# A change to a kernel

A Trainium2 kernel in raw Bass. Each change is traced through the code before it is run; then its result is given, and at the end why.

## The inputs

From the reference program:

~~~python
D_MODEL = 1024
BATCH = 1
SEQ = 256
DEPTH = 2
DEC_BATCH = 8
DEC_SEQ = 8
PAST_LEN = 2048
PAGE_SIZE = 128
GM_WIDTH = 1024
GM_GROUPS = 4
GM_GROUP_DIM = GM_WIDTH // GM_GROUPS
GM_CHUNK = 128
HG_HEADS = 8
HG_DK = 128
HG_DV = 128
HG_WIDTH = HG_HEADS * HG_DK
HG_CHUNK = 64
D_FF = 2816
N_EXPERTS = 8
TOP_K = 2
D_FF_EXPERT = 2816
N_DENSE = (DEPTH + 1) // 2
N_MOE = DEPTH // 2
IN_COLS = 2 * GM_WIDTH + 4 * HG_WIDTH + 2 * D_MODEL
EPS = 1e-6
kernel_name = "hybrid_gmlp_hgrn2_decoder_step"
_drawn_inputs = setup_inputs
def setup_inputs(seed: int = 0) -> dict:
    key = jax.random.key(seed)
    ks = jax.random.split(key, 40)
    nrm = lambda k, shape, s: jax.random.normal(k, shape, jnp.float32) * s
    d = D_MODEL
    return {
        "x_prompt": nrm(ks[0], (BATCH, SEQ, d), 1.0),
        "x_sample": nrm(ks[1], (DEC_BATCH, DEC_SEQ, d), 1.0),
        "c_prompt": nrm(ks[2], (BATCH, d), 1.0),
        "c_sample": nrm(ks[3], (DEC_BATCH, d), 1.0),
        "state_hgrn": nrm(ks[4], (DEPTH, DEC_BATCH, HG_HEADS, HG_DK, HG_DV), 0.5),
        "w_in": nrm(ks[5], (DEPTH, d, IN_COLS), d ** -0.5),
        "gm_ln_w": 1.0 + nrm(ks[6], (DEPTH, GM_WIDTH), 0.02),
        "gm_ln_b": nrm(ks[7], (DEPTH, GM_WIDTH), 0.02),
        "gm_ws": nrm(ks[8], (DEPTH, GM_GROUPS, GM_CHUNK, GM_CHUNK), GM_CHUNK ** -0.5),
        "gm_bs": 1.0 + nrm(ks[9], (DEPTH, GM_GROUPS, GM_CHUNK), 0.02),
        "hg_lb_raw": nrm(ks[10], (DEPTH, HG_WIDTH), 0.5),
        "hg_norm_w": 1.0 + nrm(ks[11], (DEPTH, HG_DV), 0.02),
        "w_branch_a": nrm(ks[12], (DEPTH, GM_WIDTH, d), GM_WIDTH ** -0.5),
        "w_branch_b": nrm(ks[13], (DEPTH, HG_WIDTH, d), HG_WIDTH ** -0.5),
        "w_out": nrm(ks[14], (DEPTH, d, d), d ** -0.5),
        "w_ada": nrm(ks[15], (DEPTH, d, 6 * d), 0.5 * d ** -0.5),
        "b_ada": nrm(ks[16], (DEPTH, 6 * d), 0.02),
        "norm_pre_mix": 1.0 + nrm(ks[17], (DEPTH, d), 0.02),
        "norm_post_mix": 1.0 + nrm(ks[18], (DEPTH, d), 0.02),
        "norm_pre_ffn": 1.0 + nrm(ks[19], (DEPTH, d), 0.02),
        "norm_post_ffn": 1.0 + nrm(ks[20], (DEPTH, d), 0.02),
        "w_ffn_gate": nrm(ks[21], (N_DENSE, d, D_FF), d ** -0.5),
        "w_ffn_up": nrm(ks[22], (N_DENSE, d, D_FF), d ** -0.5),
        "w_ffn_down": nrm(ks[23], (N_DENSE, D_FF, d), D_FF ** -0.5),
        "w_router": nrm(ks[24], (N_MOE, d, N_EXPERTS), d ** -0.5),
        "b_router": nrm(ks[25], (N_MOE, N_EXPERTS), 0.01),
        "w_exp_gate": nrm(ks[26], (N_MOE, N_EXPERTS, d, D_FF_EXPERT), d ** -0.5),
        "w_exp_up": nrm(ks[27], (N_MOE, N_EXPERTS, d, D_FF_EXPERT), d ** -0.5),
        "w_exp_down": nrm(ks[28], (N_MOE, N_EXPERTS, D_FF_EXPERT, d), D_FF_EXPERT ** -0.5),
    }
def setup_inputs(seed=0):
    import zlib
    import numpy as np
    out = dict(_drawn_inputs(seed))
    spreads = {}
    factors = {'gm_ln_w': 7.736,
     'gm_ln_b': 8.885,
     'gm_bs': 10.394,
     'hg_norm_w': 3.793,
     'norm_post_mix': 2.731,
     'norm_post_ffn': 3.095,
     'b_router': 2.852}
    for name, (base, spread) in spreads.items():
        noise = np.random.default_rng([zlib.crc32(name.encode()), seed]).standard_normal(out[name].shape)
        drawn = base * np.exp(spread * noise) if base else spread * noise
        out[name] = __import__('jax').numpy.asarray(drawn.astype(out[name].dtype))
    for name, factor in factors.items():
        out[name] = (out[name] * factor).astype(out[name].dtype)
    return out
~~~

## The kernel

This version passes the check below. Parts that the changes do not touch are left out, as marked.

~~~python
from contextlib import ExitStack
import numpy as np
import concourse.bass as bass
from concourse import mybir
F32 = mybir.dt.float32
F32R = mybir.dt.float32r
I32 = mybir.dt.int32
U8 = mybir.dt.uint8
U32 = mybir.dt.uint32
ALU = mybir.AluOpType
ACT = mybir.ActivationFunctionType
AX = mybir.AxisListType
P = 128
D = 1024
KD = D // P
TP = 256
NS, LS = 8, 8
TS = NS * LS
T = TP + TS
SEQS = 1 + NS
# ... lines 21 to 51 left out
assert JAUX % 2 == 0
# ... lines 53 to 55 left out
GROUP_BANKS = [(0, 1, 2, 3), (6, 7, 2, 3), (0, 1, 6, 7)]
# ... lines 57 to 64 left out
RIDES = {("ga", 0): [(0, "o", 0), (9, "norm", 0)],
         ("ga", 1): [(0, "o", 1), (4, "within", 0), (9, "norm", 1)],
         ("ga", 2): [(0, "o", 2), (4, "read", 0), (9, "norm", 2), (10, "step", 0), (12, "step", 1)],
         ("ga", 3): [(0, "o", 3), (4, "read", 1), (9, "norm", 3), (10, "step", 2), (12, "step", 3)],
         ("gb", 0): [(0, "read", 2), (4, "step", 4), (6, "step", 5), (8, "read", 3), (12, "step", 6), (14, "step", 7)],
         ("gb", 1): [(0, "read", 4), (4, "step", 8), (6, "step", 9), (8, "read", 5), (12, "step", 10), (14, "step", 11)],
         ("gb", 2): [(0, "read", 6), (4, "read", 7), (8, "spread", 0), (9, "spread", 1), (10, "step", 12), (12, "step", 13),
                     (14, "spread", 2), (15, "spread", 3)],
         ("gb", 3): [(1, "norm", 4), (6, "step", 14), (10, "step", 15)]}
# ... lines 74 to 76 left out
LASTS = {"o": 4, "within": 4, "read": 4, "step": 2, "norm": 1, "spread": 1}
# ... lines 78 to 91 left out
def weight_units():
# ... lines 93 to 108 left out
    assert not left
# ... lines 110 to 116 left out
C_ID, C_IOTA, C_TRI, C_UPPER, C_SEQ, C_IOTA8, C_N = 0, 128, 256, 384, 512, 520, 528
def constants():
    c = np.zeros((P, C_N), np.float32)
    i = np.arange(P)
    c[:, C_ID:C_ID + P] = np.eye(P)
# ... lines 122 to 124 left out
    c[:TS, C_SEQ:C_SEQ + NS] = i[:TS, None] // LS == np.arange(NS)[None, :]
# ... lines 126 to 137 left out
class Seen:
# ... lines 139 to 147 left out
    def step(self, ins, sem):
        ins.then_inc(sem, 1)
        self.next(sem)
def build(nc, a, out):
    ctx = ExitStack()
    with ctx:
        sems = {}
        def sem(name):
            if name not in sems:
                sems[name] = ctx.enter_context(nc.semaphore(name))
            return sems[name]
        low = (nc.sbuf_base + 31) // 32 * 32
        def at(name, shape, dt, offset):
            return nc.alloc_sbuf_tensor_at(name, shape, dt, offset=low + offset, align_bytes=16)
        RING = 0
        O_X = 73728
# ... lines 164 to 170 left out
        O_V = O_I + 12288
        O_A = O_V + 12288
        O_M = O_A + 10240
# ... lines 174 to 183 left out
        X = at("x", [P, KD, T], F32, O_X)
# ... lines 185 to 212 left out
        SA = at("sa", [P, KD, T], F32, O_A)
        BA = at("ba", [P, 1280], F32, O_A)
        BB = at("bb", [P, 640], F32, O_A + 5120)
# ... lines 216 to 238 left out
        SPARE = at("spare", [P, 1], F32, O_R + 2304)
        R0 = O_R + 320
        LG = at("lg", [P, TT, NE], F32, R0)
        TOPV = at("topv", [P, TT, 8], F32, R0 + 96)
        TOPI = at("topi", [P, TT, 8], U32, R0 + 192)
        TOPF = at("topf", [P, TT, 2], F32, R0 + 288)
        S1 = at("s1", [P, TT, NE], F32, R0 + 320)
        S2 = at("s2", [P, TT, NE], F32, R0 + 416)
        SEL = at("sel", [P, TT, NE], F32, R0 + 512)
        WT = at("wt", [P, TT, NE], F32, R0 + 608)
        PR = at("pr", [P, TT, 4], F32, R0 + 704)
        POS = at("pos", [P, TT, NE], F32, R0 + 768)
        CNT = at("cnt", [P, 8, NE], F32, R0 + 864)
        POSJ = at("posj", [P, TT, JOBS + 1], F32, R0 + 1184)
        WJ = at("wj", [P, TT, JOBS + 1], F32, R0 + 1376)
        OH = at("oh", [P, 3, NE], F32, R0 + 1568)
        JT = at("jt", [P, TT, NE], F32, R0 + 1696)
        XI = at("xi", [1, 8], I32, R0 + 1824)
        XF = at("xf", [P, 8], F32, R0 + 1856)
        o = O_M
        CF = at("cf", [P, C_N], F32, o)
        CSF = at("csf", [P, KD, SEQS], F32, o + 7952)
        SUM = at("sum", [P, ADA_N], F32, o + 8240)
# ... lines 262 to 268 stand in the diff
        RST = at("rst", [P, 512], F32, o + 8416)
        KM = at("km", [P, HEADS, P], F32, o + 8416)
        WSTR = at("wstr", [P, G4, P], F32, o + 16096)
        RSTD = at("rstd", [P, 512], F32, o + 10464)
        AM = at("am", [P, KD, SEQS], F32, o + 12512)
        LB = at("lb", [P, DEPTH, KD], F32, o + 12800)
        OML = at("oml", [P, DEPTH, KD], F32, o + 12864)
        LT = at("lt", [P, 3, KD], F32, o + 12928)
        BP = at("bp", [P, HEADS, 2], F32, o + 13024)
        BS = at("bs", [P, HEADS, NS], F32, o + 13088)
        BN = at("bn", [P, TT, 12], F32, o + 13344)
# ... lines 280 to 286 stand in the diff
        for l in range(DEPTH):
            for p in PARTS:
                src = {"A": a["w_branch_a"], "B": a["w_branch_b"], "O": a["w_out"]}.get(p, a["w_in"])
                wide[l, p] = (src[l].rearrange("(k p) n -> p k n", p=P), COL.get(p, 0))
        ada_src = [a["w_ada"][l].rearrange("(k p) n -> p k n", p=P) for l in range(DEPTH)]
        gate_src = a["w_ffn_gate"][0].rearrange("(k p) n -> p k n", p=P)
        up_src = a["w_ffn_up"][0].rearrange("(k p) n -> p k n", p=P)
        down_src = a["w_ffn_down"][0].rearrange("(k p) n -> p k n", p=P)
        raw_in = [sem(f"raw_in{n}") for n in range(RAW_UNITS)]
        hi_made, lo_made = sem("hi_made"), sem("lo_made")
        unit_used = sem("unit_used")
        psum_out = sem("psum_out")
        ada_made, rows_out, turned = sem("ada_made"), sem("rows_out"), sem("turned")
        aux_in, aux_out = sem("aux_in"), sem("aux_out")
        sq_made, sq_used, ms_made, std_made = sem("sq_made"), sem("sq_used"), sem("ms_made"), sem("std_made")
        dve_step = sem("dve_step")
        x_ready = sem("x_ready")
        operand = sem("operand")
        m_raw = [sem(f"m_raw{n}") for n in range(RAW_RING)]
        m_hi, m_lo, m_used = sem("m_hi"), sem("m_lo"), sem("m_used")
        gate_out, prod_made, y_made = sem("gate_out"), sem("prod_made"), sem("y_made")
        m_aux_in, m_aux_out, p_made, gt_hi = sem("m_aux_in"), sem("m_aux_out"), sem("p_made"), sem("gt_hi")
# ... lines 309 to 328 left out
        def _(sp):
# ... lines 330 to 367 left out
            def load_job(job, e, first=False):
# ... lines 369 to 371 left out
                for n in range(PAIRS):
                    if not (first and n < RAW_RING):
                        sp.wait_ge(m_used, job * PAIRS + (n - RAW_RING + 1))
                    for j in range(2):
# ... lines 376 to 381 left out
                        sp.dma_start(MRAW[:, n % RAW_RING, 2 * w * j:2 * w * (j + 1)].unsqueeze(1),
# ... lines 383 to 399 left out
        def _(dve):
# ... lines 401 to 413 left out
            def modulation(q, n, src):
                V.tensor_tensor(MOD[:, 2 * q:2 * q + 2 * n, :], src,
                                VEC[:, 0, 2 * q:2 * q + 2 * n].unsqueeze(2).broadcast_to([P, 2 * n, SEQS]), ALU.add)\
# ... lines 417 to 432 left out
            def st(ins):
                see.step(ins, dve_step)
# ... lines 435 to 437 left out
            def stats_dve(n, size, tiles, rows=P):
                nsq[0] += tiles
                dve.wait_ge(sq_used, nsq[0])
                V.tensor_scalar(RST[0:rows, 0:n], PS[0:rows, 6, 0:n], 1.0 / size, EPS, ALU.mult, ALU.add)\
                    .then_inc(ms_made, 1)
                see.next(std_made)
                see.step(V.reciprocal(RSTD[0:rows, 0:n], RST[0:rows, 0:n]), dve_step if rows == P else sem("heads_rstd"))
            def seq(m):
                return m[:, :, 1:SEQS].unsqueeze(3).broadcast_to([P, m.shape[1], NS, LS])
            def samples(t):
                return t[:, :, TP:T].rearrange("p k (s t) -> p k s t", s=NS)
            def over_k(rb, n):
                return rb.unsqueeze(1).broadcast_to([P, n, rb.shape[1]])
            def pre_norm_dve(l, w, sh, sc, parts, with_stats=True, lows=None):
# ... lines 452 to 454 left out
                st(V.scalar_tensor_tensor(AM[:, :, :], MOD[:, sc:sc + KD, :], 1.0,
                                          VEC[:, 1, w + 8 * l:w + 8 * l + 8].unsqueeze(2).broadcast_to([P, KD, SEQS]),
                                          ALU.add, ALU.mult))
# ... lines 458 to 460 left out
                st(V.tensor_tensor(samples(ht), samples(X), seq(AM), ALU.mult))
# ... lines 462 to 466 left out
                def half(h):
                    ks = slice(4 * h, 4 * h + 4)
                    st(V.tensor_tensor(ht[:, ks, TP:T], ht[:, ks, TP:T], over_k(rb[:, TP:T], 4), ALU.mult))
                    see.step(V.tensor_tensor(samples(ht[:, ks]), samples(ht[:, ks]),
                                             seq(MOD[:, sh + 4 * h:sh + 4 * h + 4, :]), ALU.add), sem("hs_made"))
# ... lines 472 to 476 left out
                def low(d):
                    dve.wait_ge(sem("xr_made"), made[d])
                    see.next(sem("h_hi"))
                    V.scalar_tensor_tensor(v3(parts[1])[:, d, 0:TP], ht[:, d, 0:TP], MOD[:, sh + d, 0:1],
                                           v3(parts[0])[:, d, 0:TP].bitcast(F32), ALU.add, ALU.subtract)\
                        .then_inc(operand, 1)
                made = []
                for d in range(KD):
                    if d % 4 == 0:
                        half(d // 4)
                    made.append(see.note(V.scalar_tensor_tensor(ht[:, d, 0:TP], X[:, d, 0:TP], AM[:, d, 0:1],
# ... lines 488 to 490 left out
                    if d:
                        low(d - 1)
                    if d % 4 == 0:
                        low_samples(d // 4)
                if parts is not None:
                    low(KD - 1)
                mark["hs"] = see.n[id(sem("hs_made"))]
            def gate_dve(l, w, g):
                dve.wait_ge(ada_made, (g + KD) // 2)
                see.step(V.tensor_tensor(AM[:, :, :], MOD[:, g:g + KD, :],
                                         VEC[:, 1, w + 8 * l:w + 8 * l + 8].unsqueeze(2).broadcast_to([P, KD, SEQS]),
# ... lines 502 to 511 left out
                gated_samples(k)
            def post_norm_dve(c=None):
                stats_dve(T, D, KD)
                made = []
                for q in range(5):
                    s, p = slice(2 * q, 2 * q + 2), slice(2 * q - 2, 2 * q)
                    if q == 3 and c is not None:
                        dve.wait_ge(psum_out, c + 1)
                        dve.wait_ge(dve_step, gated_samples(3))
                    if q < 4:
                        made.append(see.note(V.tensor_tensor(SA[:, s, :], SA[:, s, :], over_k(RSTD[:, 0:T], 2),
                                                             ALU.mult), dve_step))
                    if q:
                        dve.wait_ge(dve_step, made[q - 1])
                        V.tensor_tensor(X[:, p, :], X[:, p, :], SA[:, p, :], ALU.add).then_inc(x_ready, 2)
                        see.n[id(x_ready)] = see.n.get(id(x_ready), 0) + 2
            b = aux()
            cs = PS[:, b, 0:P].rearrange("p (k t) -> p k t", k=KD)[:, :, 0:SEQS]
            see.step(V.tensor_copy(CSF[:, :, :], cs), sem("csf_made"))
            see.step(V.memset(CS[:, :, :, SEQS:ADA_N].bitcast(F32), 0.0), sem("cs_made"))
            see.step(V.tensor_copy(CS[:, :, 0, 0:SEQS], cs), sem("cs_made"))
            V.tensor_tensor(CS[:, :, 1, 0:SEQS], cs, CS[:, :, 0, 0:SEQS].bitcast(F32), ALU.subtract).then_inc(aux_out, 1)
# ... lines 534 to 539 stand in the diff
                if k < 4:
                    t, h = k // 2, k % 2
                    V.tensor_copy(X[:, 4 * h:4 * h + 4, t * P:(t + 1) * P],
                                  PS[:, b, :].rearrange("p (k t) -> p k t", k=4)).then_inc(aux_out, 1)
                else:
                    V.tensor_copy(X[:, :, TP:T], PS[:, b, :].rearrange("p (k t) -> p k t", k=KD)).then_inc(aux_out, 1)
            dve.wait_ge(aux_out, 6)
            b = aux()
            V.tensor_copy(VEC[:, 0, 0:96], PS[:, b, 0:96])
            V.tensor_copy(VEC[:, 1, 0:82], PS[:, b, P:P + 82]).then_inc(aux_out, 1)
            dve.wait_ge(aux_out, 7)
            lb0, lb1 = VEC[:, 1, 64:72], VEC[:, 1, 72:80]
            st(V.tensor_tensor(LT[:, 2, :], lb0, lb1, ALU.max))
            V.tensor_tensor(LT[:, 0:2, :], VEC[:, 1, 64:80].rearrange("p (l k) -> p l k", l=2),
                            LT[:, 2:3, :].broadcast_to([P, 2, KD]), ALU.subtract).then_inc(sem("lb_shifted"), 1)
            def first_modulation(i):
                see.next(turned)
                modulation(FIRST_PAIRS[i], 1,
                           PS[:, 4 + i % 2, 0:32].rearrange("p (t n) -> p t n", t=2)[:, :, 0:SEQS])
                dve.wait_ge(ada_made, i + 1)
            lo_until(6)
            first_modulation(0)
# ... lines 562 to 566 left out
            st(V.scalar_tensor_tensor(AM[:, :, :], MOD[:, KD:2 * KD, :], 1.0,
                                      VEC[:, 1, 0:KD].unsqueeze(2).broadcast_to([P, KD, SEQS]), ALU.add, ALU.mult))
            st(V.tensor_tensor(samples(HT), samples(X), seq(AM), ALU.mult))
            st(V.tensor_tensor(HT[:, :, TP:T], HT[:, :, TP:T],
                               RSTD[:, TP:T].unsqueeze(1).broadcast_to([P, KD, TS]), ALU.mult))
            for d in range(KD):
                see.note(V.scalar_tensor_tensor(HT[:, d, 0:TP], X[:, d, 0:TP], AM[:, d, 0:1], RSTD[:, 0:TP],
                                                ALU.mult, ALU.mult), sem("xr_made"))
            dve.wait_ge(sem("xr_made"), KD)
            for i in range(4):
                first_modulation(4 + i)
                ks = slice(2 * i, 2 * i + 2)
                shift = MOD[:, ks, 1:SEQS].unsqueeze(3).broadcast_to([P, 2, NS, LS])
                see.step(V.tensor_tensor(samples(HT[:, ks]), samples(HT[:, ks]), shift, ALU.add), sem("hs_made"))
                see.next(sem("h_hi"))
                V.tensor_tensor(v3(H1L)[:, ks, TP:T], HT[:, ks, TP:T], v3(H1H)[:, ks, TP:T].bitcast(F32), ALU.subtract)
                for d in range(2 * i, 2 * i + 2):
                    see.next(sem("h_hi"))
                    V.scalar_tensor_tensor(v3(H1L)[:, d, 0:TP], HT[:, d, 0:TP], MOD[:, d, 0:1],
                                           v3(H1H)[:, d, 0:TP].bitcast(F32), ALU.add, ALU.subtract).then_inc(operand, 1)
# ... lines 587 to 589 left out
            st(V.tensor_tensor(LT[:, 2, :], LT[:, 0, :], LT[:, 1, :], ALU.add))
            st(V.reciprocal(LT[:, 2, :], LT[:, 2, :]))
            st(V.tensor_tensor(LT[:, 0:2, :], LT[:, 0:2, :], LT[:, 2:3, :].broadcast_to([P, 2, KD]), ALU.mult))
            st(V.tensor_tensor(LT[:, 1, :], LT[:, 0, :], LT[:, 1, :], ALU.add))
            st(V.tensor_tensor(LB[:, :, :], LT[:, 0:2, :], LT[:, 0:1, :].broadcast_to([P, 2, KD]), ALU.subtract))
            st(V.tensor_scalar(OML[:, :, :], LB[:, :, :], -1.0, 1.0, ALU.mult, ALU.add))
            lo_until(ADA_FIRST + HI_UNITS)
            for l in range(DEPTH):
# ... lines 598 to 605 left out
                for h in range(HEADS):
                    V.tensor_scalar(FG[:, h, :], FG[:, h, :], OML[:, l, h:h + 1], LB[:, l, h:h + 1], ALU.mult, ALU.add)
# ... lines 608 to 612 left out
                def scores(level, units):
                    for k in range(units):
                        b = aux()
                        if k < 4:
                            src = PS[:, b, :].rearrange("p (h t) -> p h t", h=4)
                            dst = SC[:, k * 512:(k + 1) * 512].rearrange("p (h t) -> p h t", h=4)
                            m = CM[:, level:level + 1, :].broadcast_to([P, 4, P])
                        else:
                            src = PS[0:TS, b, :].rearrange("p (h t) -> p h t", h=8)
                            dst = SC[0:TS, 2048:2560].rearrange("p (h t) -> p h t", h=8)
                            m = CM[0:TS, level:level + 1, 0:TS].broadcast_to([TS, 8, TS])
                        V.copy_predicated(dst, m, src).then_inc(aux_out, 1)
                        dve.wait_ge(aux_out, x[0])
                def level_scores(n):
                    m = LEVELS[n]
                    for k in range(2):
                        b = aux()
                        src = PS[:, b, :].rearrange("p (h t b i) -> p t h b i", h=4, t=2, i=m)
                        for t in range(2):
# ... lines 632 to 634 left out
                            ins = V.copy_predicated(dst[:, :, :, 1 - t],
                                                    cm.unsqueeze(1).broadcast_to([P, 4, P // (2 * m), m]), src[:, t])
                        ins.then_inc(aux_out, 1)
                        dve.wait_ge(aux_out, x[0])
                    if m < LS:
# ... lines 640 to 643 left out
                        V.copy_predicated(dst[:, :, :, 1], cm.unsqueeze(1).broadcast_to([TS, 8, TS // (2 * m), m]),
                                          src[:, :, :, 1]).then_inc(aux_out, 1)
                        dve.wait_ge(aux_out, x[0])
                def level(n):
                    m = LEVELS[n]
                    toks = T if m < LS else TP
# ... lines 650 to 656 left out
                    for c0, size, first in ((0, P, 0), (P, P, 1), (TP, TS, 0))[:3 if m < LS else 2]:
# ... lines 658 to 661 left out
                        for t5, half in ((q5, 1 - first), (k5, first)):
                            ins = V.tensor_tensor(t5[:, :, :, half, :], t5[:, :, :, half, :],
                                                  c5[:, :, :, 1 - half].unsqueeze(3).broadcast_to(shape), ALU.mult)
                    st(ins)
                    if m == LS // 2:
                        p4 = cur[:, 0:HEADS * (T // m)].rearrange("p (h b two) -> p h b two", h=HEADS, two=2)
                        V.tensor_tensor(BS[:, :, :], p4[:, :, TP // LS:, 0], p4[:, :, TP // LS:, 1], ALU.mult)
                        p4 = p4[:, :, 0:TP // LS, :]
                        nbo = TP // LS
# ... lines 671 to 683 left out
                for k in range(4):
# ... lines 685 to 689 left out
                        level_scores(k - 1)
                    after(c)
                    if k == 0:
                        see.step(V.tensor_tensor(QQ[:, :, :], QQ[:, :, :], FG[:, :, :], ALU.mult), sem("level_made"))
                    else:
                        level(k - 1)
                def v_rows(op):
                    for t in range(TT):
                        n = P if t < 2 else TS
                        ins = op(t, n)
                    return ins
                for k in range(4):
                    c = BASE[l, "i"] + k
                    after(c)
                    if k == 0:
                        dve.wait_ge(psum_out, BASE[l, "v"] + 4)
                        for h in range(2):
                            ins = v_rows(lambda t, n: V.bn_stats(BN[0:n, t, 6 * h:6 * h + 6],
                                                                 VT[0:n, t, 512 * h:512 * h + 512]))
                        st(ins)
                        st(v_rows(lambda t, n: V.bn_aggr(MV[0:n, t, 0:2], BN[0:n, t, :])))
                        if l == 0:
# ... lines 712 to 717 stand in the diff
                                                               MV[0:n, t, 3:4], ALU.subtract, ALU.mult)))
                    if k == 2:
                        b = aux()
                        turned_ws = PS[:, b, :].rearrange("p (g t) -> p g t", g=G4)
                        st(V.tensor_tensor(WSTR[:, :, :], turned_ws,
                                           CF[:, C_TRI:C_TRI + P].unsqueeze(1).broadcast_to([P, G4, P]), ALU.mult))
                        V.tensor_tensor(WSTR[:, :, :], turned_ws, WSTR[:, :, :], ALU.subtract).then_inc(aux_out, 1)
                        dve.wait_ge(sem("ln_in"), 32 * (l + 1))
                        st(v_rows(lambda t, n: V.tensor_tensor(VT[0:n, t, :], VT[0:n, t, :], LNW[0:n, :], ALU.mult)))
                    if k == 3:
                        see.step(v_rows(lambda t, n: V.tensor_tensor(VT[0:n, t, :], VT[0:n, t, :], LNB[0:n, :],
                                                                     ALU.add)), sem("v_ready"))
                b = aux()
                V.tensor_tensor(WST[:, :, :], PS[:, b, :].rearrange("p (g t) -> p g t", g=G4),
                                CF[:, C_UPPER:C_UPPER + P].unsqueeze(1).broadcast_to([P, G4, P]), ALU.mult)\
                    .then_inc(aux_out, 1)
                b = aux()
                V.tensor_tensor(WSS[:, :, :], PS[0:TS, b, 0:G4 * TS].rearrange("p (g t) -> p g t", g=G4),
                                CF[0:TS, C_UPPER:C_UPPER + TS].unsqueeze(1).broadcast_to([TS, G4, TS]), ALU.mult)\
                    .then_inc(aux_out, 1)
                for k in range(4):
                    c = BASE[l, "u"] + k
# ... lines 740 to 743 left out
                    see.step(V.tensor_tensor(T2[:, :, :], T1[:, 0], PS[:, 4:6, 0:T], ALU.mult), sem("a_made"))
# ... lines 745 to 760 left out
                for k in range(4):
# ... lines 762 to 776 left out
                    if k == 2:
                        for n in range(2):
                            b = aux()
                            for h in range(4):
                                ins = V.scalar_tensor_tensor(ST[:, 1, 4 * n + h, :], ST[:, 0, 4 * n + h, :],
                                                             BP[:, 4 * n + h, 1:2], PS[:, b, h * P:(h + 1) * P],
                                                             ALU.mult, ALU.add)
# ... lines 784 to 787 left out
                def o_norm(dst, src, g):
                    stats_dve(512, P, 1)
                    st(V.tensor_tensor(dst, src, RSTD[:, :].rearrange("p (h t) -> p h t", h=dst.shape[1]), ALU.mult))
                    see.step(V.scalar_tensor_tensor(dst, dst, VEC[:, 1, 80 + l:81 + l], g, ALU.mult, ALU.mult),
                             sem("on_made"))
                def ride(what, n):
# ... lines 794 to 805 left out
                    elif what == "read":
                        b = aux()
                        part = OS[:, :, n * LS:(n + 1) * LS]
                        V.tensor_tensor(part, part, PS[:, b, 0:HEADS * LS].rearrange("p (h t) -> p h t", h=HEADS),
                                        ALU.add).then_inc(aux_out, 1)
                        mark["read", l, n] = x[0]
                    elif what == "step":
                        s, (old, _) = n // 2, state(n // 2)
                        b = aux()
                        for h in range(4 * (n % 2), 4 * (n % 2) + 4):
                            ins = V.scalar_tensor_tensor(old[:, h, :], old[:, h, :], BS[:, h, s:s + 1],
                                                         PS[:, b, (h % 4) * P:(h % 4 + 1) * P], ALU.mult, ALU.add)
# ... lines 818 to 829 left out
                    else:
                        dve.wait_ge(aux_out, mark["read", l, NS - 1])
                        o_norm(HT[:, :, TP:T], OS[:, :, :], GS[:, :, TP:T])
                for k in range(4):
# ... lines 834 to 838 left out
                    see.step(V.tensor_tensor(SA[:, 2 * k:2 * k + 2, :], SA[:, 2 * k:2 * k + 2, :], T1[:, 1],
# ... lines 840 to 851 left out
                for k in range(4):
# ... lines 853 to 860 left out
                    see.step(V.tensor_tensor(SA[:, 2 * k:2 * k + 2, :], SA[:, 2 * k:2 * k + 2, :], T2[:, :, :],
                                             ALU.add), sem("merged"))
# ... lines 863 to 907 left out
            def choose(job):
                for t in range(TT):
                    V.tensor_scalar(PM[:, t, :], CF[:, C_IOTA:C_IOTA + P], POSJ[:, t, bass.ds(job, 1)], None,
                                    ALU.is_equal)
                V.tensor_copy(WC[:, :].unsqueeze(2), WJ[:, :, bass.ds(job, 1)]).then_inc(p_made, 1)
# ... lines 913 to 926 left out
            V.tensor_tensor(LG[:, 0:2, :], PS[:, 0, 0:16].rearrange("p (t e) -> p t e", e=8),
                            BR[:, :].unsqueeze(1).broadcast_to([P, 2, NE]), ALU.add)
            st(V.tensor_tensor(LG[0:TS, 2, :], PS[0:TS, 0, 16:24], BR[0:TS, :], ALU.add))
# ... lines 930 to 937 left out
            io = CF[:, C_IOTA8:C_IOTA8 + 8].unsqueeze(1).broadcast_to([P, TT, NE])
            V.tensor_tensor(S1[:, :, :], io, TOPF[:, :, 0:1].broadcast_to([P, TT, NE]), ALU.is_equal)
            st(V.tensor_tensor(S2[:, :, :], io, TOPF[:, :, 1:2].broadcast_to([P, TT, NE]), ALU.is_equal))
            st(V.tensor_tensor(SEL[:, :, :], S1[:, :, :], S2[:, :, :], ALU.add))
            see.step(V.memset(SEL[TS:P, 2, :], 0.0), sem("sel_made"))
# ... lines 943 to 945 left out
            st(V.tensor_scalar(PR[:, :, 1:2], PR[:, :, 0:1], 1.0, None, ALU.add))
            st(V.reciprocal(PR[:, :, 2:3], PR[:, :, 1:2]))
            st(V.tensor_tensor(PR[:, :, 3:4], PR[:, :, 0:1], PR[:, :, 2:3], ALU.mult))
            V.tensor_tensor(S1[:, :, :], S1[:, :, :], PR[:, :, 2:3].broadcast_to([P, TT, NE]), ALU.mult)
            st(V.tensor_tensor(S2[:, :, :], S2[:, :, :], PR[:, :, 3:4].broadcast_to([P, TT, NE]), ALU.mult))
            st(V.tensor_tensor(WT[:, :, :], S1[:, :, :], S2[:, :, :], ALU.add))
# ... lines 952 to 954 left out
            st(V.tensor_scalar(POS[:, :, :], posv[:, 0:TT, :], 1e6, None, ALU.add))
            st(V.tensor_tensor(POS[:, :, :], POS[:, :, :], SEL[:, :, :], ALU.mult))
            st(V.tensor_scalar(POS[:, :, :], POS[:, :, :], -1e6, None, ALU.add))
# ... lines 958 to 976 left out
            def first_table():
                V.tensor_scalar(CNT[:, 1, :], CNT[:, 0, :], float(P), None, ALU.is_gt)
                st(V.tensor_scalar(CNT[:, 2, :], CNT[:, 0, :], float(2 * P), None, ALU.is_gt))
                st(V.tensor_tensor(CNT[:, 3, :], CNT[:, 1, :], CNT[:, 2, :], ALU.add))
                st(V.memset(CNT[:, 4, 0:1], 0.0))
                for e in range(1, NE):
                    st(V.tensor_tensor(CNT[:, 4, e:e + 1], CNT[:, 4, e - 1:e], CNT[:, 3, e - 1:e], ALU.add))
                st(V.tensor_tensor(CNT[:, 5, :], CNT[:, 4, :], CNT[:, 3, :], ALU.add))
            def extra_table(k):
# ... lines 986 to 988 left out
                st(V.tensor_scalar(OH[:, 1, :], CNT[:, 4, :], float(P), -float(P * (1 + k)), ALU.mult, ALU.add))
                st(V.tensor_tensor(JT[:, :, :], POS[:, :, :], OH[:, 1:2, :].broadcast_to([P, TT, NE]), ALU.add))
                st(V.tensor_scalar(JT[:, :, :], JT[:, :, :], 1.0, None, ALU.add))
                st(V.tensor_tensor(JT[:, :, :], JT[:, :, :], OH[:, 0:1, :].broadcast_to([P, TT, NE]), ALU.mult))
                st(V.tensor_reduce(POSJ[:, :, NE + k], JT[:, :, :], AX.X, ALU.add))
                st(V.tensor_scalar(POSJ[:, :, NE + k], POSJ[:, :, NE + k], -1.0, None, ALU.add))
                st(V.tensor_tensor(JT[:, :, :], WT[:, :, :], OH[:, 0:1, :].broadcast_to([P, TT, NE]), ALU.mult))
                st(V.tensor_reduce(WJ[:, :, NE + k], JT[:, :, :], AX.X, ALU.add))
                st(V.tensor_tensor(OH[:, 2, :], OH[:, 0, :], CF[:, C_IOTA8:C_IOTA8 + 8], ALU.mult))
                st(V.tensor_reduce(XF[:, k:k + 1], OH[:, 2, :], AX.X, ALU.add))
            def job_dve(job, first=False):
                for p in range(PAIRS):
# ... lines 1001 to 1019 left out
                    for s, what, k in SIDE[p]:
                        bank = 4 + s % 2
                        if what == "combine":
                            dve.wait_ge(m_aux_in, job * JAUX + (s + 1))
                            V.tensor_tensor(SA[:, k, :], SA[:, k, :], PS[:, bank, 0:T], ALU.add)\
# ... lines 1025 to 1053 left out
            for d in range(KD):
                dve.wait_ge(m_aux_in, extra * JAUX + (NE * JAUX + d + 1))
                V.tensor_tensor(SA[:, d, :], SA[:, d, :], PS[:, 4 + d % 2, 0:T], ALU.add).then_inc(m_aux_out, 1)
# ... lines 1057 to 1069 left out
        def _(act):
# ... lines 1071 to 1101 left out
            def out_chunk(c, k):
                j = k % 2
                if k == 3:
                    A.activation(ROOT1[:, :], ONES[:, 0:1], ACT.Sqrt)
# ... lines 1106 to 1123 left out
            def square_x(number):
                for d in range(KD):
                    if number:
                        act.wait_ge(x_ready, KD * (number - 1) + d + 1)
                    square(X[:, d, :])
# ... lines 1129 to 1160 left out
            for d in range(4):
                square(X[:, d, :])
            rows_copy(1)
            hi_until(8)
            for d in range(4, KD):
                square(X[:, d, :])
# ... lines 1167 to 1185 left out
            for l in range(DEPTH):
# ... lines 1187 to 1254 left out
                def alone(n):
                    if n >= 3:
                        act.wait_ge(aux_out, mark["st", l, n - 3])
                    A.activation(IM[:, n % 3, :], IT[:, 2, 512 * (n % 2):512 * (n % 2) + 512], ACT.Copy,
                                 scale=CF[:, C_SEQ + n // 2:C_SEQ + n // 2 + 1]).then_inc(sem("im_made"), 1)
# ... lines 1260 to 1276 left out
                for k in range(4):
# ... lines 1278 to 1280 left out
                    if k == 2:
                        act.wait_ge(aux_out, mark["read", l, NS - 1])
# ... lines 1283 to 1354 left out
            def job_act(job):
                A.activation(SPARE[:, 0:1], ONES[:, 0:1], ACT.Silu)
# ... lines 1357 to 1394 left out
        def _(pool):
            see = Seen(pool)
            small = sem("small_in")
            pool.dma_start(CF[:, :], a["const_f"]).then_inc(small, 16)
# ... lines 1399 to 1402 left out
                               a[k].rearrange("l (j p) -> (l j) p", p=P)).then_inc(vec, 16)
            pool.dma_start(VR[80:82, 1, :], a["hg_norm_w"]).then_inc(vec, 16)
            pool.memset(ONES[:, :], 1.0).then_inc(sem("ones_set"), 1)
            see.step(pool.memset(MARK[:, :], 0.0), sem("mark_zero"))
            pool.memset(MARK[:, 3:4], 1.0).then_inc(sem("mark_set"), 1)
            for t in (H1H, H1L):
                pool.memset(t[:, KD * T:KD * T + 64].bitcast(F32), 0.0).then_inc(sem("tail_set"), 1)
            pool.dma_start(SC[:, 0:8 * P].rearrange("p (l t) -> p l t", l=8), a["const_m"]).then_inc(sem("mask_in"), 16)
            pool.wait_ge(sem("mask_in"), 16)
            pool.tensor_copy(CM[:, :, :], SC[:, 0:8 * P].rearrange("p (l t) -> p l t", l=8)).then_inc(sem("mask_made"), 1)
            see.next(sem("mask_made"))
            for l in range(DEPTH):
                if l:
                    pool.wait_ge(unit_used, ENDS[DOWN_BASE + 3] + 1)
                ws_in, bs_in = sem("ws_in"), sem("bs_in")
                pool.memset(WSRS[:, :, :], 0.0).then_inc(sem("wsrs_zero"), 1)
                pool.dma_start(LNW[:, :], a["gm_ln_w"][l:l + 1, :].broadcast_to([P, D])).then_inc(sem("ln_in"), 16)
                pool.dma_start(LNB[:, :], a["gm_ln_b"][l:l + 1, :].broadcast_to([P, D])).then_inc(sem("ln_in"), 16)
                pool.dma_start(WSR[:, :, :], a["gm_ws"][l].rearrange("g t s -> t g s")).then_inc(ws_in, 16)
                pool.dma_start(WSRR[:, :, :], a["gm_ws_r"][l].rearrange("g t s -> t g s")).then_inc(ws_in, 16)
                see.next(sem("wsrs_zero"))
                for s in range(NS):
                    pool.dma_start(WSRS[s * LS:(s + 1) * LS, :, s * LS:(s + 1) * LS],
# ... lines 1426 to 1438 stand in the diff
                pool.dma_start(out["v"][l].rearrange("s t d -> (s t) d"), VT[0:TS, 2, :]).then_inc(sem("v_stored"), 16)
                pool.wait_ge(sem("level_made"), 8 * l + 2)
                see.step(pool.memset(KTM[TS:P, 2, :], 0.0), sem("ktm_zero"))
                def load_state(s):
                    t, place = state(s)
                    if s < 2:
                        pool.wait_ge(unit_used, ENDS[BASE[l, "A"] + 3])
                    elif s == 2:
                        pool.wait_ge(sem("sp_stored"), 16 * (l + 1))
                    elif s == 3:
                        pool.wait_ge(aux_out, mark["o", l, 3])
                    else:
                        pool.wait_ge(sem(f"st_stored{place}"), 16 * (2 * l + 1))
                    pool.dma_start(t, a["state_hgrn"][l, s].rearrange("h k v -> k h v"))\
                        .then_inc(sem(f"st_in{place}"), 16)
                pool.wait_ge(aux_out, mark["s2", l])
                pool.dma_start(out["sp"][l, 0].rearrange("h k v -> k h v"), ST[:, 1]).then_inc(sem("sp_stored"), 16)
                for s in range(3):
                    load_state(s)
                for s in range(NS):
                    if s + 3 < NS:
                        load_state(s + 3)
# ... lines 1461 to 1466 left out
            pool.dma_start(BR[:, :], a["b_router"][0:1, :].broadcast_to([P, NE])).then_inc(sem("wr_in"), 16)
            for t in (HMH[TS:P, 2, :], HML[TS:P, 2, :]):
                see.step(pool.memset(t.bitcast(F32), 0.0), sem("hm_zero"))
            for t in (YEH, PTS, YEL):
                see.step(pool.memset(t[:, :].bitcast(F32), 0.0), sem("pool_step"))
# ... lines 1472 to 1480 left out
        def _(pe):
# ... lines 1482 to 1489 left out
            def stat(first, last, n=T, src=None):
# ... lines 1491 to 1496 left out
                M.matmul(PS[:, 6, 0:n], ONES[:, :], square_slot(counts["sq"] - 1) if src is None else src,
# ... lines 1498 to 1506 left out
            def warm(n, bank):
                for _ in range(n):
                    M.matmul(PS[:, bank, 0:T], ONES[:, :], CF[:, 0:T], start=True, stop=True)
# ... lines 1510 to 1558 left out
            def pause_turn(s):
                pe.wait_ge(rows_out, PAUSE_PAIRS[s] + 4)
                for t in range(8):
                    ins = M.transpose(PS[:, 7, 256 + 16 * t:256 + 16 * t + SEQS], ROWSP[0:SEQS, t * P:(t + 1) * P],
                                      CF[0:SEQS, C_ID:C_ID + SEQS])
# ... lines 1564 to 1624 left out
            def first_turn(i):
# ... lines 1626 to 1628 left out
                for t in range(2):
                    s = slice(i * CW + t * P, i * CW + (t + 1) * P)
                    if 2 * i in DIRECT:
                        ins = M.transpose(PS[:, 4 + i % 2, 16 * t:16 * t + SEQS], ROWS0[0:SEQS, s],
                                          CF[0:SEQS, C_ID:C_ID + SEQS])
# ... lines 1634 to 1640 left out
            for d in range(KD):
                ins = M.transpose(PS[:, b, d * 16:d * 16 + SEQS], CT[:, d * P:(d + 1) * P], CF[0:SEQS, C_ID:C_ID + SEQS])
# ... lines 1643 to 1646 left out
            for k in range(5):
# ... lines 1648 to 1652 left out
                else:
                    for d in range(KD):
                        ins = M.transpose(PS[:, b, d * TS:(d + 1) * TS], XTM[0:TS, 2, d * P:(d + 1) * P],
                                          CF[0:TS, C_ID:C_ID + TS])
# ... lines 1657 to 1659 left out
            M.transpose(PS[:, b, 0:96], VR[0:96, 0, :], CF[0:96, C_ID:C_ID + 96])
            M.transpose(PS[:, b, P:P + 82], VR[0:82, 1, :], CF[0:82, C_ID:C_ID + 82]).then_inc(aux_in, 1)
# ... lines 1662 to 1675 left out
            for l in range(DEPTH):
# ... lines 1677 to 1699 left out
                def level(n):
# ... lines 1701 to 1708 left out
                    if m < LS:
# ... lines 1710 to 1720 left out
                        scores(5)
                    else:
                        level(k - 1)
                for k in range(4):
                    tokens(H1, l)(BASE[l, "i"] + k, k % 2, k)
                    if k == 1:
                        pe.wait_ge(sem("ws_in"), 16 * 10 * (l + 1))
                        b = aux()
                        for g in range(G4):
                            ins = M.transpose(PS[:, b, g * P:(g + 1) * P], WSRR[:, g, :], ident)
                        ins.then_inc(aux_in, 1)
                pe.wait_ge(sem("ws_in"), 16 * 10 * (l + 1))
                b = aux()
                for g in range(G4):
                    ins = M.transpose(PS[:, b, g * P:(g + 1) * P], WSR[:, g, :], ident)
                ins.then_inc(aux_in, 1)
                b = aux()
                for g in range(G4):
                    ins = M.transpose(PS[0:TS, b, g * TS:(g + 1) * TS], WSRS[:, g, :], CF[0:TS, C_ID:C_ID + TS])
                ins.then_inc(aux_in, 1)
                for k in range(4):
                    c = BASE[l, "u"] + k
# ... lines 1743 to 1749 stand in the diff
                    for m in range(2):
# ... lines 1751 to 1757 stand in the diff
                        ins = M.matmul(o_[:, TP:T], VT[0:TS, 2, s], WSS[:, g, :], start=False, stop=True,
                                       skip_group_check=True)
                    ins.then_inc(sem("mixed"), 1)
                    if k in (1, 3):
                        pe.wait_ge(sem("a_made"), 4 * l + k + 1)
                        level(3 + k // 2)
                for k in range(4):
                    c = BASE[l, "g"] + k
                    channels(H1, l)(c, k % 2, k)
                    if k in (1, 3):
                        level(5 + k // 2)
                pe.wait_ge(sem("a_lo"), 4 * l + 4)
                for k in range(4):
                    c = BASE[l, "A"] + k
                    channels(H2, l)(c, k % 2, k)
                    if k == 0:
                        pe.wait_ge(sem("level_made"), 8 * l + 8)
                        for n in range(4):
                            b = aux()
                            for h in range(4):
                                ins = M.transpose(PS[:, b, h * P:(h + 1) * P],
                                                  KK[:, 4 * (n % 2) + h, P * (n // 2):P * (n // 2) + P], ident)
# ... lines 1780 to 1794 left out
                def ride(what, n, at_):
                    b = 4 + (x[0] - 1) % 2
                    if what == "o":
                        h, t = 2 * n + at_ // 2, at_ % 2
                        s, q = slice(h * P, (h + 1) * P), (h % 4) * P
                        o_ = PS[:, b, (at_ // 2) * TP + t * P:(at_ // 2) * TP + (t + 1) * P]
                        u0 = (2 * t + h // 4) * 512 + q
                        ins = M.matmul(o_, IT[:, t, s], SC[:, u0:u0 + P], start=True, stop=(t == 0))
                        if t:
                            ins = M.matmul(o_, ST[:, 0, h, :], QQ[:, h, P:TP], start=False, stop=True)
# ... lines 1805 to 1808 left out
                    elif what == "read":
                        for h in range(2 * at_, 2 * at_ + 2):
                            ins = M.matmul(PS[:, b, h * LS:(h + 1) * LS], state(n)[0][:, h, :],
                                           QQ[:, h, TP + n * LS:TP + (n + 1) * LS], start=True, stop=True)
                    elif what == "spread":
                        ins = M.matmul(PS[:, b, :], CF[0:4, C_ID + n:C_ID + n + 1].broadcast_to([4, P]), RSTD[0:4, :],
# ... lines 1815 to 1822 left out
                def riding(part, k):
                    def side(slot):
                        for first, what, n in RIDES[part, k]:
# ... lines 1826 to 1829 left out
                            elif what != "norm" and first <= slot < first + LASTS[what]:
                                if slot == first:
# ... lines 1832 to 1836 left out
                                    if what == "step":
# ... lines 1838 to 1929 left out
            for t in range(TT + 1):
                o_ = PS[:, 1, 8 * t:8 * t + 8]
                for e in range(min(t, TT)):
                    ins = M.matmul(o_, ONES[:, :], SEL[:, e, :], start=(e == 0), stop=(t == TT and e == TT - 1))
                if t < TT:
                    ins = M.matmul(o_, CF[:, C_TRI:C_TRI + P], SEL[:, t, :], start=(t == 0), stop=True)
# ... lines 1936 to 1946 left out
            def combine(d, bank):
                o_, s = PS[:, bank, 0:T], slice(d * P, (d + 1) * P)
                M.matmul(o_, YEH[:, s], PTS[:, :], start=True, stop=False)
                return M.matmul(o_, YEL[:, s], PTS[:, :], start=False, stop=True)
# ... lines 1951 to 1955 left out
            def job_pe(job):
# ... lines 1957 to 1961 left out
                def gate_up(p, halves):
                    g, k, w = p // KD, p % KD, GROUPS[p // KD][1]
                    hi_, lo_ = pair(p)
                    for i in halves:
                        for j in range(2):
                            s = slice((2 * j + i) * w, (2 * j + i + 1) * w)
                            o_ = PS[:, GROUP_BANKS[g][2 * i + j], 0:w]
                            M.matmul(o_, XEH[:, k, :], hi_[:, s], start=(k == 0), stop=False)
                            M.matmul(o_, XEL[:, k, :], hi_[:, s], start=False, stop=False)
# ... lines 1971 to 2052 left out
            for h in range(2):
                pe.wait_ge(x_ready, 3 * KD + 4 * h + 4)
                for t in range(TT):
                    b, n, t0 = (4 + t if h else (0, 1, 3)[t]), (P if t < 2 else TS), P * t
                    for d in range(4):
                        ins = M.transpose(PS[0:n, b, d * P:(d + 1) * P], X[:, 4 * h + d, t0:t0 + n], ident)
# ... lines 2059 to 2063 left out
OUTPUTS = {"yp": (1, TP, D), "ys": (NS, LS, D), "sp": (DEPTH, 1, HEADS, P, P), "ss": (DEPTH, NS, HEADS, P, P),
           "v": (DEPTH, NS, LS, D)}
def kernel(**inputs):
# ... lines 2067 to 2072 left out
    arrays["gm_bs_r"] = np.ascontiguousarray(arrays["gm_bs"][:, :, ::-1])
# ... lines 2074 to 2083 left out
~~~

## The check

Each version is built for the chip and then run in the instruction-level simulator with its race detector on. The run must end, and the outputs must be finite and agree with the reference within bounds. A version can fail by a data race, a semaphore race, a deadlock, NaN or inf, wrong values, a read of memory that it has not written, or a refusal by the build. The simulator fills memory that was never written with NaN and refuses most reads of bytes that still belong to an earlier tile. The race detector takes semaphore waits and drains, with what follows from them, as order. Queue order serves between TensorE's matmuls and transposes, except in the row-tile case below; on another engine it does not order a compute instruction's write after an earlier compute instruction's read, whatever the distance. It also counts as data races, when nothing orders them, two engines on one PSUM bank and 32-partition quadrant, reads included; two matmuls from different row tiles of one tiling mode into one bank and quadrant; and two Pool instructions in which different Q7 cores both read or both write the same 16 partitions, the cores being counted from each operand's start partition. A wait on an engine's compute instruction covers its earlier compute instructions. Most reads of SBUF or PSUM bytes last written under another tensor's name are refused, padding included.

## Change 1, to the kernel above

~~~diff
--- before.py
+++ after.py
@@ -262,7 +262,8 @@
         ROOT1 = at("root1", [P, 1], F32, o + 8288)
         MARK = at("mark", [P, 7], F32, o + 8320)
         CM = at("cm", [P, 8, P], U8, o + 2112)
-        ONES = at("ones", [P, P], F32, o + 3136)
+        ONESR = at("ones", [P, P], F32R, o + 3136)
+        ONES = ONESR[:, :].bitcast(F32)
         MOD = at("mod", [P, 2 * ADA_TILES, SEQS], F32, o + 3648)
         VEC = at("vec", [P, 2, P], F32, o + 7104)
         CS = at("cs", [P, KD, 2, ADA_N], F32R, O_M + 18656)
@@ -280,7 +281,9 @@
         MV = at("mv", [P, TT, 4], F32, o + 13488)
         T1 = at("t1", [P, 2, 2, T], F32, o + 13536)
         BGS = at("bgs", [P, T], F32, O_A + 7680)
-        assert low + o + 19296 <= nc.sbuf_usable_end, (low + o + 18656, nc.sbuf_usable_end)
+        BGSR = at("bgsr", [P, T], F32R, O_A + 8960)
+        SECOND = at("second", [P, 1], F32, o + 19296)
+        assert low + o + 19300 <= nc.sbuf_usable_end, (low + o + 18656, nc.sbuf_usable_end)
         PS = ctx.enter_context(nc.psum_tensor("ps", [P, 8, 512], F32))
         ident = CF[:, C_ID:C_ID + P]
         wide = {}
@@ -534,6 +537,8 @@
             V.tensor_tensor(SUM[64:64 + 2 * ADA_N, :], CF[64:64 + 2 * ADA_N, C_ID + 64:C_ID + 64 + ADA_N],
                             CF[64:64 + 2 * ADA_N, C_ID + 64 + ADA_N:C_ID + 64 + 2 * ADA_N], ALU.add)\
                 .then_inc(sem("sum_made"), 1)
+            st(V.tensor_reduce(SECOND[:, :], CF[:, C_ID + 1:C_ID + P:32], AX.X, ALU.add))
+            st(V.tensor_scalar(SECOND[:, :], SECOND[:, :], -1.0, None, ALU.mult))
             lo_until(2)
             for k in range(5):
                 b = aux()
@@ -712,6 +717,10 @@
                             st(V.memset(MV[TS:P, 2, :], 1.0))
                         V.tensor_scalar(MV[:, :, 2:3], MV[:, :, 1:2], EPS, None, ALU.add).then_inc(sem("var_made"), 1)
                     if k == 1:
+                        dve.wait_ge(sem("bs_in"), 16 * 12 * (l + 1))
+                        st(V.tensor_copy(BGSR[:, :], BGS[:, :]))
+                        V.scalar_tensor_tensor(BGSR[:, :], BGSR[:, :].bitcast(F32), SECOND[:, 0:1], BGS[:, :],
+                                               ALU.mult, ALU.add).then_inc(sem("bias_made"), 1)
                         see.next(sem("vstd_made"))
                         st(V.reciprocal(MV[:, :, 3:4], MV[:, :, 2:3]))
                         st(v_rows(lambda t, n: V.tensor_scalar(VT[0:n, t, :], VT[0:n, t, :], MV[0:n, t, 0:1],
@@ -1426,13 +1435,14 @@
                                    a["gm_ws"][l, :, 0:LS, 0:LS].rearrange("g t s -> t g s")).then_inc(ws_in, 16)
                 if l:
                     pool.wait_ge(x_ready, 2 * KD)
+                see.step(pool.memset(BGS[:, :], 0.0), sem("bs_zero"))
                 for g in range(G4):
                     row = a["gm_bs"][l, g:g + 1, :]
                     for t in range(2):
-                        pool.dma_start(BGS[32 * g:32 * g + 1, t * P:(t + 1) * P],
-                                       (row, a["gm_bs_r"][l, g:g + 1, :])[t]).then_inc(bs_in, 16)
-                    pool.dma_start(BGS[32 * g:32 * g + 1, TP:T].rearrange("p (s t) -> p s t", s=NS),
-                                   row[:, 0:LS].unsqueeze(1).broadcast_to([1, NS, LS])).then_inc(bs_in, 16)
+                        pool.dma_start(BGS[32 * g:32 * g + 2, t * P:(t + 1) * P],
+                                       (row, a["gm_bs_r"][l, g:g + 1, :])[t].broadcast_to([2, P])).then_inc(bs_in, 16)
+                    pool.dma_start(BGS[32 * g:32 * g + 2, TP:T].rearrange("p (s t) -> p s t", s=NS),
+                                   row[:, 0:LS].unsqueeze(1).broadcast_to([2, NS, LS])).then_inc(bs_in, 16)
                 see.step(pool.memset(IT[TS:P, 2, :], 0.0), sem("it_zero"))
                 pool.memset(SC[:, :], 0.0).then_inc(sem("sc_zero"), 1)
                 see.next(sem("v_ready"))
@@ -1743,7 +1753,7 @@
                     channels(H1, l)(c, k % 2, k)
                     if k == 0:
                         pe.wait_ge(sem("v_ready"), l + 1)
-                        pe.wait_ge(sem("bs_in"), 16 * 12 * (l + 1))
+                        pe.wait_ge(sem("bias_made"), l + 1)
                     pe.wait_ge(aux_out, x[0])
                     if k or l:
                         pe.wait_ge(sem("a_made"), 4 * l + k)
@@ -1751,7 +1761,7 @@
                         n = 2 * k + m
                         g, s = n // 2, slice(n * P, (n + 1) * P)
                         o_ = PS[:, 4 + m, :]
-                        M.matmul(o_[:, 0:T], ONES[32 * g:32 * g + 1, :], BGS[32 * g:32 * g + 1, :], start=True, stop=False,
+                        M.matmul(o_[:, 0:T], ONESR[32 * g:32 * g + 2, :], BGSR[32 * g:32 * g + 2, :], start=True, stop=False,
                                  skip_group_check=True)
                         M.matmul(o_[:, 0:P], VT[:, 0, s], WST[:, g, :], start=False, stop=False, skip_group_check=True)
                         M.matmul(o_[:, P:TP], VT[:, 1, s], WSTR[:, g, :], start=False, stop=False, skip_group_check=True)
~~~

### Trace

1. The diff, hunk by hunk.
 - `ones` becomes an F32R tensor `ONESR`; `ONES` is its F32 bitcast.
 - `BGSR` is added at `O_A + 8960` and `SECOND` at `o + 19296`; the assert grows by 4 bytes.
 - DVE prologue: `SECOND` is built from `CF` by a reduce and a negation, two `st` steps.
 - DVE, chunk i, `k == 1`: a wait on `bs_in`, a copy to `BGSR`, and a `scalar_tensor_tensor` that increments `bias_made`.
 - Pool: a memset of `BGS` stepping `bs_zero`; each bias DMA now writes two partitions.
 - PE, chunk u: the wait on `bs_in` becomes a wait on `bias_made`.
 - PE: the bias matmul uses `ONESR` and `BGSR` with K=2 instead of F32 with K=1, banks 4 and 5.

2. Does the changed type of `ones` break its uses? The printed uses are `ONES[:, :]` and `ONES[:, 0:1]`, both plain slices of an access pattern. The pool still writes it with `pool.memset(ONES[:, :], 1.0)`, under the name `ones`. The F32 readers (`M.matmul(..., ONES[:, :], SEL...)`, the Sqrt warm-up) keep F32. F32R bytes produced by a memset through a bitcast also occur in `CS[:, :, :, SEQS:ADA_N].bitcast(F32)` and `t[:, KD * T:KD * T + 64].bitcast(F32)`. The value 1.0 is exact in any rounding.

3. Space. T = 320, so a [P, T] F32 tile takes 1280 bytes. `BGS` covers O_A+7680 to 8960, and `BGSR` 8960 to 10240, which is exactly `O_M`. `BA` covers 0 to 5120, `BB` 5120 to 7680. `SA` is 8·320·4 = 10240 and overlays all of them. `CS` starts at o+18656; the old limit 19296 gives 640 bytes = 8·2·ADA_N·4, so ADA_N = 10. `T1` ends at 13536+5120 = 18656. `SECOND` at 19296 is therefore past every printed tile, and 19296 is a multiple of 16. Whether 4 more bytes fit needs left-out offsets and the usable end; no printed line decides it.

4. The value of `SECOND`. The slice `C_ID + 1:C_ID + P:32` picks identity columns 1, 33, 65 and 97. The row sum is 1 on exactly those partitions and 0 elsewhere; after the multiply it is -1 and -0. The reduction output is F32 [P, 1]. The neighbouring `SUM` instruction before it already reads `CF`, which arrives in one DMA. Each of the two steps goes through `see.step`, which increments `dve_step` and waits, so the in-place scaling does not read stale data. The Trainium skill's VectorE page says a [P,1] statistic read by the next op without a semaphore is stale; here the steps and many later waits stand between.

5. Do extra `dve_step` increments upset fixed thresholds? Printed waits use numbers returned by `see.note` or `gated_samples`, such as `made[q - 1]`. These shift with the count. No printed wait holds a literal for `dve_step`.

6. The bias DMAs. For g=0: destination `BGS[0:2, 0:128]`, source [1,128] broadcast to [2,128]. The third is [2,8,8] on both sides, from `row[:, 0:LS].unsqueeze(1)`. For g=3 the rows are 96 and 97. Three DMAs times four groups is 12, so `16 * 12 * (l + 1)` is 192, then 384. The memset before them is stepped, so the pool waits for it before issuing the DMAs, and all 128 partitions become written under the name `bgs`.

7. Can the full-height memset land on live data at l=0? The old DMAs wrote partitions 0, 32, 64 and 96 of the same columns at the same place, so a wide tile there would already have collided. The overlays in the left-out lines cannot be ruled out by print. At l=1 the pool first waits `x_ready` for 16. Each post norm adds 4·2 = 8, two of them per layer give 16, and the last increment belongs to the add that reads `SA[:, 6:8, :]`. Every earlier user of bytes 7680 to 10240 in that layer precedes it. DVE's own layer-0 reads of `BGS` also precede it. Ordered.

8. The DVE part at l=0. `bs_in` 192 is met once the pool has issued its bias DMAs, which come after only `wsrs_zero` and DMA starts. At l=1 the pool additionally waits for `unit_used` one unit past the FFN, which comes with layer 1's first f chunk, and for `x_ready` 16, from layer 0. None depends on chunk i of the same layer, so no cycle appears.

9. Are the instructions right in value? The copy rounds `BGS` to hi in `BGSR`, and `st` waits. On partition 32g: hi·(-0) + b = b, written as F32R, giving hi. On 32g+1: hi·(-1) + b = b - hi, giving lo. Elsewhere 0. With ones in both stationary rows the matmul gives hi + lo, close to fp32 for biases near 10. The in-place operand has identical input and output patterns, and in0, in1 and the scalar all start at partition 0.

10. Ordering of the `BGSR` write at l=1 against older accesses. The bytes were last used as `SA` chunk 7. DVE's wait on `bs_in` 384 implies the pool's `x_ready` wait, which covers the final `SA` read. PE's layer-0 reads of `BGSR` precede `mixed`, then `a_made`, then all of the layer's later work. At l=0 the overlay is unwritten as `SA` until the merge phase. After u, `SA[:, 2k:2k+2]` at k=3 overwrites both `BGS` and `BGSR`; the same path of completed u matmuls orders it, and the stt lies behind the PE reads through `bias_made`.

11. Does PE lose anything with the removed wait? `bias_made` reaches l+1 only after the stt, which follows the `bs_in` wait. A single increment per layer comes from one engine, and layer 1's comes after layer 0's u chunks. `bs_in` at 192 cannot be met by layer-1 increments, since those follow `x_ready` 16. No semaphore race.

12. The matmul. The stationary operand is [2, 128] and the moving one [2, 320], both starting at 32g, both F32R, output 320 columns ≤ 512. The Trainium skill's TensorE page takes the row tile from the operands' start partition at 0/32/64/96, and K=2 stays inside the same 32-row strip as K=1. The output remains in one bank with `start=True`, so the zero region and the following accumulating matmuls are unchanged. Types match between the two operands; the F32 matmuls after it add into fp32 PSUM.

13. Two new semaphore names, `bs_zero` and `bias_made`, join a set whose total is not printed in full.

14. Weighing. The riskiest new access is the DVE write of `BGSR` over `SA` bytes in layer 1; `dve.wait_ge(sem("bs_in"), 16 * 12 * (l + 1))` closes it through `pool.wait_ge(x_ready, 2 * KD)`. What remains is the 4-byte space growth and unseen overlays at O_A+8960. The forecast is that the version passes.

Verdict before the run: it passes the check (chance of passing: 77 in 100).

### Result

The version passed the check. It also gave the right result on a Trainium2 chip.

## Why change 1 passed

A near version read memory that it had not written, or went out of bounds:

~~~text
RuntimeError: Attempt to read data for sbuf tensor onesr_170 (id: 127) accessed memory that's potentially conflicting with
  - ones_150 (line 161, 
~~~

From that version to this one:

~~~diff
--- before.py
+++ after.py
@@ -263,5 +263,6 @@
         MARK = at("mark", [P, 7], F32, o + 8320)
         CM = at("cm", [P, 8, P], U8, o + 2112)
-        ONES = at("ones", [P, P], F32, o + 3136)
+        ONESR = at("ones", [P, P], F32R, o + 3136)
+        ONES = ONESR[:, :].bitcast(F32)
         MOD = at("mod", [P, 2 * ADA_TILES, SEQS], F32, o + 3648)
         VEC = at("vec", [P, 2, P], F32, o + 7104)
@@ -283,5 +284,4 @@
         BGSR = at("bgsr", [P, T], F32R, O_A + 8960)
         SECOND = at("second", [P, 1], F32, o + 19296)
-        ONESR = at("onesr", [P, P], F32R, o + 3136)
         assert low + o + 19300 <= nc.sbuf_usable_end, (low + o + 18656, nc.sbuf_usable_end)
         PS = ctx.enter_context(nc.psum_tensor("ps", [P, 8, 512], F32))
~~~

The easiest place to break was the new float32r stationary operand, `ONESR[32 * g:32 * g + 2, :]`. Its bytes are filled once, by `pool.memset(ONES[:, :], 1.0)`. This version allocates one tensor, `ONESR = at("ones", [P, P], F32R, o + 3136)`, and makes `ONES = ONESR[:, :].bitcast(F32)` a view of it. The memset, the float32 readers and the new bias matmul therefore all use the tensor `ones`.

The near version allocated `ones` as F32 and a second tensor `onesr` at the same `o + 3136`. Nothing printed writes through `onesr`. Its message, "Attempt to read data for sbuf tensor onesr_170", names `ones_150` as the conflict. The reading instruction is not named; it is likely the bias matmul, the only printed use of `ONESR`. The deciding rule comes from the check: most reads of bytes last written under another tensor's name are refused. A bitcast keeps the name, and a second allocation does not.

The other new operand, the moving one, has its own writer: DVE writes `BGSR` under its own name, and `pe.wait_ge(sem("bias_made"), l + 1)` holds the matmul until the last of those writes. The value 1.0 itself was never in doubt. What the near version would do on a chip is not run.

The trace in hindsight. Step 2 decided it: the pool still writes through `ONES`, now a bitcast, under the name `ones`.

Step 8 is false in "come after only `wsrs_zero` and DMA starts": the pool also waits `mask_in` at 16 and `mask_made` first. No cycle follows from these.

Step 10 is false in "the stt lies behind the PE reads through `bias_made`": the PE reads lie behind the stt.

Step 3 left the last 4 bytes open, and the passing build settles that they fit. Steps 7 and 10 rested partly on left-out lines for the layer-0 overlays, and step 13 left the semaphore total open. The pass shows no fault there for this build.

To carry over: when a change needs an SBUF constant that a memset wrote, like `ones`, in a second dtype of the same width, check that the new operand is a bitcast of the tensor that was written, not a second allocation at the same offset, most reads of which this check refuses.
